# A change to a kernel

A Trainium2 kernel in raw Bass. Each change is traced through the code before it is run; then its result is given, and at the end why.

## The inputs

From the reference program:

~~~python
D_MODEL = 1024
BATCH = 1
SEQ = 256
DEPTH = 1
HEAD_DIM = 64
SB_HEADS = 8
DIL_GROUPS = ((128, 1), (512, 4), (2048, 16))
DIL_HEADS_PER_GROUP = 4
N_DIL_GROUPS = len(DIL_GROUPS)
DIL_HEADS = DIL_HEADS_PER_GROUP * N_DIL_GROUPS
SB_WIDTH = SB_HEADS * HEAD_DIM
DIL_WIDTH = DIL_HEADS * HEAD_DIM
DIL_OUT_WIDTH = DIL_HEADS_PER_GROUP * HEAD_DIM
IN_COLS = 3 * SB_WIDTH + 3 * DIL_WIDTH + 2 * D_MODEL
Q_BLOCK = 128
ROPE_THETA = 10000.0
PEER_HEADS = 8
PEER_NKEYS = 128
PEER_EXPERTS = PEER_NKEYS * PEER_NKEYS
PEER_QDIM = 256
PEER_HALF = PEER_QDIM // 2
PEER_TOPK = 16
PEER_TOKEN_CHUNK = 128
N_MOD = 6
EPS = 1e-6
PLE_DIM = 256
SGU_CHUNK = 128
SGU_GROUPS = 8
SGU_WIDTH = D_MODEL
SGU_GROUP_DIM = SGU_WIDTH // SGU_GROUPS
ATT_HEADS = 16
ATT_WIDTH = ATT_HEADS * HEAD_DIM
MOBA_BLOCK = 256
MOBA_TOPK = 3
Q_CHUNK = 64
REL_BUCKETS = 32
REL_MAX_DIST = 1024
D_FF = 4 * D_MODEL
SPLITS = (SGU_WIDTH, SGU_WIDTH, ATT_WIDTH, ATT_WIDTH, ATT_WIDTH, D_MODEL, D_MODEL)
def setup_inputs(seed=0):
    out = dict(first_inputs(seed))
    for name, value in second_inputs(seed + 1).items():
        if name != "x":
            out[name + "_2"] = value
    return out
def setup_inputs(seed=0):
    import zlib
    import numpy as np
    out = dict(_drawn_inputs(seed))
    spreads = {}
    factors = {'b_ada': 5.446,
     'g_mix': 8.0,
     'g_ffn': 6.124,
     'ln_v_g_2': 4.943,
     'ln_v_b_2': 8.0,
     'norm_ple_g_2': 26.278}
    for name, (base, spread) in spreads.items():
        noise = np.random.default_rng([zlib.crc32(name.encode()), seed]).standard_normal(out[name].shape)
        drawn = base * np.exp(spread * noise) if base else spread * noise
        out[name] = __import__('jax').numpy.asarray(drawn.astype(out[name].dtype))
    for name, factor in factors.items():
        out[name] = (out[name] * factor).astype(out[name].dtype)
    return out
~~~

## The kernel

This version passes the check below. Parts that the changes do not touch are left out, as marked.

~~~python
from contextlib import ExitStack
import numpy as np
import concourse.bass as bass
from concourse import mybir
F32 = mybir.dt.float32
U32 = mybir.dt.uint32
ALU = mybir.AluOpType
ACT = mybir.ActivationFunctionType
AX = mybir.AxisListType
P = 128
T, D = 256, 1024
TT, KC = T // P, D // P
HD = 64
# ... lines 14 to 25 left out
SCALE = HD ** -0.5
GELU_A, GELU_C = 0.044715, float(np.sqrt(2.0 / np.pi))
# ... lines 28 to 34 left out
BY_TENSOR = (2, 0, 2) + 9 * (0,)
CHUNKS = (0, 2, 1, 3) + tuple(range(4, 12))
NTH = {ch: n for n, ch in enumerate(CHUNKS)}
ARENA = 28964
BANKS = ("M0", "M1", "SA", "S0", "S1", "T0", "T1", "OT")
VECTORS = ("c", "g_mix", "g_ffn", "g_final", "norm_mix_g_2", "norm_ffn_g_2", "norm_ple_g_2", "norm_final_g_2")
STICKS = [(s, j) for lo in (0, 2) for s in ("sq", "sk") for j in (lo, lo + 1)]
FIRST = list(STICKS)
FIRST += [("sv", j) for j in range(SB_PAIRS)]
FIRST += [(s, x) for x in range(6) for s in ("dq", "dk")]
# ... lines 45 to 54 left out
WINDOW = {name: w for w, (name, _) in enumerate(GROUPS)}
# ... lines 56 to 74 left out
    by = "DVE" if by_vector(n) else "PE"
# ... lines 76 to 101 left out
SLOT, BEFORE = {}, {}
loads, held = [0] * RING, [None] * RING
order = list(range(RING))
for n, name in enumerate(FIRST):
# ... lines 106 to 122 left out
LAST = ((("ple0", 0, 512), ("ple1", 512, 1024)), (("ple0", 0, 512), ("ple1", 512, 768), ("ple1b", 768, 1024)))
class Steps:
    def __init__(self, sem):
        self.sem, self.n, self.reg, self.per, self.at = sem, 0, None, 0, 0
    def tick(self):
        self.n += 1
        return self.sem
# ... lines 130 to 136 left out
def build(nc, A, K, out):
    with ExitStack() as ctx:
        def sb(name, shape, dt=F32):
            return ctx.enter_context(nc.sbuf_tensor(name, shape, dt))
        def sem(name):
            return ctx.enter_context(nc.semaphore(name))
# ... lines 143 to 146 left out
        xT = sb("xT", [P, KC, T])
        hT = sb("hT", [P, KC, T])
        tmp = sb("tmp", [P, KC, T])
        merged = sb("merged", [P, KC, T])
        roots = sb("roots", [P, 2, T])
# ... lines 152 to 156 left out
        col = {n: vecT[:, KC * i:KC * (i + 1)] for i, n in enumerate(VECTORS)}
# ... lines 158 to 164 left out
        iota = sb("iota", [P, TOPK])[:, :]
        arena = sb("arena", [P, ARENA])
        carved = [0]
        def carve(*shape, dt=F32):
            n = int(np.prod(shape))
            ap = arena[:, carved[0]:carved[0] + n]
            carved[0] += n
            assert carved[0] <= ARENA, carved[0]
            if dt is not F32:
                ap = ap.bitcast(dt)
            if len(shape) == 2:
                ap = ap.rearrange("p (a b) -> p a b", b=shape[1])
            elif len(shape) == 3:
                ap = ap.rearrange("p (a b c) -> p a b c", b=shape[1], c=shape[2])
            return ap
        at_gate = carved[0]
        gate = carve(TT * KC, 2, P)
        qs, ks = carve(SB_PAIRS, T), carve(SB_PAIRS, T)
        vs = carve(TT, SBW)
        at_dil = carved[0]
        roped = carve(DIL_G * DIL_HP, 2, T)
        vd = carve(TT, DILW)
        osb, odl = carve(SB_PAIRS, T), carve(DIL_HP, T)
        mark = carved[0]
        zm, ez, sp = carve(2, 512), carve(2, 512), carve(2, 512)
        carved[0] = mark
# ... lines 191 to 203 stand in the diff
        dg = carve(8, P)
        mark = carved[0]
        ada_sum = carve(3, 512)
        carved[0] = mark
        qT = carve(4, P)
        s16 = carve(2, TOPK)
        i16 = carve(2, TOPK, dt=U32)
        i16f = carve(2, TOPK)
        cand, cand_w = carve(TOPK, TOPK), carve(TOPK * TOPK)
        hot = carve(2 * TOPK, TOPK)
        pos = carve(TOPK, dt=U32)
        pos_ab = carve(2, TOPK, dt=U32)
        pos_f = carve(2, TOPK)
        pick = carve(2, TOPK)
# ... lines 218 to 228 left out
        tile_merged = merged[:, 0:4, :].rearrange("p a t -> p (a t)").rearrange("p (c t) -> p c t", t=P)
        h_rows = [h_rows0, merged[:, 4:8, :].rearrange("p a t -> p (a t)")]
        row_slots = [own_rows[:, n, :] for n in range(OWN)]
        row_slots += [b[:, :, :].rearrange("p c t -> p (c t)") for b in (tmp, merged)]
        row_slots += [ring[:, n:n + 2, :, :].rearrange("p s c n -> p (s c n)") for n in range(0, VR, 2)]
        ada_slots = [arena[:, lo:lo + KC * 512].rearrange("p (c n) -> p c n", n=512)
                     for lo in (at_rows, at_rows + KC * 512, at_gate, at_dil)]
# ... lines 236 to 255 left out
        rel1 = carve(AH, T)
# ... lines 257 to 261 left out
        z2 = merged[:, 0:2, :].rearrange("p a t -> p (a t)")
        sq2 = merged[:, 2:4, :].rearrange("p a t -> p (a t)")
# ... lines 264 to 267 left out
        ps = {b: None for b in BANKS}
# ... lines 269 to 273 left out
        ps["T0"], ps["T1"] = twin[:, 0:512], twin[:, 512:1024]
        ps["OT"] = ctx.enter_context(nc.psum_tensor("ps_OT", [P, 512], F32))[:, :]
        done = {b: sem(f"done_{b}") for b in BANKS}
        free = {b: sem(f"free_{b}") for b in BANKS}
        claims = {b: 0 for b in BANKS}
        use = {}
        quarter_done = {}
        tile_in = [sem(f"tile_in{s}") for s in range(RING)]
        vec_in, ident_in, x_in, key_in, const_in, const2_in = (
            sem(n) for n in ("vec_in", "ident_in", "x_in", "key_in", "const_in", "const2_in"))
        ada_in = [sem(f"ada_in{s}") for s in range(4)]
        ada_used, ada_ready, mod_ready = sem("ada_used"), sem("ada_ready"), sem("mod_ready")
        setup_done, silu_half, silu_ready = sem("setup_done"), sem("silu_half"), sem("silu_ready")
        sq_ready = sem("sq_ready")
# ... lines 288 to 294 stand in the diff
        rows_in = [sem(f"rows_in{s}") for s in range(ROW_SLOTS)]
        dotted, v_used, v_added = sem("dotted"), sem("v_used"), sem("v_added")
        act_arg, act_tanh, wgt_ready, diag_ready = sem("act_arg"), sem("act_tanh"), sem("wgt_ready"), sem("diag_ready")
        w_used = sem("w_used")
        tables_in, mask_in, sgu_ready = sem("tables_in"), sem("mask_in"), sem("sgu_ready")
        diag2_ready, vec_a_in, vec_b_in = sem("diag2_ready"), sem("vec_a_in"), sem("vec_b_in")
        x_sum, root_3, x_mid, root_4, r4_ready = (sem(n) for n in ("x_sum", "root_3", "x_mid", "root_4", "r4_ready"))
        gelu_sq, gelu_arg, gelu_th, gelu_done = (sem(n) for n in ("gelu_sq", "gelu_arg", "gelu_th", "gelu_done"))
        ln_mean, ln_root, v_normed = sem("ln_mean"), sem("ln_root"), sem("v_normed")
        soft_max, soft_exp, soft_inverse = sem("soft_max"), sem("soft_exp"), sem("soft_inverse")
        gate_th, gate_used, merged2 = sem("gate_th"), sem("gate_used"), sem("merged2")
        x_out2, x_ff2, root_6, r6_ready = sem("x_out2"), sem("x_ff2"), sem("root_6"), sem("r6_ready")
        ple_th, ple_used, x_ple, last_sq, r7_ready = (sem(n) for n in ("ple_th", "ple_used", "x_ple", "last_sq", "r7_ready"))
        sum_ready, root_7 = sem("sum_ready"), sem("root_7")
        o_gained, o_ready = sem("o_gained"), sem("o_ready")
        rel1_in = sem("rel1_in")
        out_done = sem("out_done")
        dve_step, act_step = sem("dve_step"), sem("act_step")
        def last_tanh(lo, hi):
            return z2 if hi <= 512 else sq2[:, lo - 512:hi - 512]
# ... lines 315 to 321 left out
        def produced(name):
            bank, n = use[name]
            return done[bank], n + 1
        def emptied(name):
            bank, n = use[name]
            return free[bank], n + 1
        def released(name):
            return free[use[name][0]]
# ... lines 330 to 341 left out
        def _(pe):
            mm = nc.tensor.matmul
            projections = [0]
            def claim(bank, name):
                n = claims[bank]
                claims[bank] += 1
                use[name] = (bank, n)
                if n > 0:
                    pe.wait_ge(free[bank], n)
                return ps[bank]
            def claim_m(name):
                projections[0] += 1
                return claim(f"M{(projections[0] + 1) % 2}", name)
            def finish(m, name):
                m.then_inc(done[use[name][0]], 1)
# ... lines 357 to 360 left out
            def both_tiles(name):
                bank = claim_m(name)
                w = tile(name)
                for c in range(KC):
                    m = mm(bank[:, 0:T], w[:, c, :], hT[:, c, :], start=c == 0, stop=c == KC - 1)
                finish(m, name)
            def stick_half(i, half):
                name, b, lo = STICKS[i], ("M0", "M1", "T0", "T1")[i // 2], i % 2 * T
# ... lines 369 to 372 left out
                for c in range(4 * half, 4 * half + 4):
                    if i == 0:
                        pe.wait_ge(h_norm1, c + 1)
                    m = mm(ps[b][:, lo:lo + T], w[:, c, :], hT[:, c, :], start=i % 2 == c == 0, stop=i % 2 == 1 and c == KC - 1)
                if half == i % 2 == 1:
                    finish(m, name)
            def values(name, tt, tiles):
# ... lines 380 to 382 left out
                lo, n = SLOT[tiles[0]][0], len(tiles)
                for c in range(KC):
                    m = mm(bank[:, 0:n * P], hT[:, c, tile_tok(tt)], ring[:, lo:lo + n, c, :],
                           start=c == 0, stop=c == KC - 1)
                finish(m, name)
            def ada_columns(ch):
                bank = claim("S0" if ch in (0, 1, 10) else "S1", ("ada", ch))
                if ch < 4:
                    pe.wait_ge(ada_in[ch], 16)
                    for b in range(BY_TENSOR[ch]):
                        for c in range(KC):
                            mm(bank[:, b:b + 1], ada_slots[ch][:, c, b * P:(b + 1) * P], silu_c[:, 1, c:c + 1],
                               start=c == 0, stop=c == KC - 1)
                pe.wait_ge(ada_ready, NTH[ch] + 1)
                for b in range(BY_TENSOR[ch], 4):
                    m = mm(bank[:, b:b + 1], ada_sum[:, NTH[ch] % 3, b * P:(b + 1) * P], ones[:, 0:1],
                           start=True, stop=True)
                finish(m, ("ada", ch))
            def head_rows(hh):
                return slice(HD * (hh % 2), HD * (hh % 2) + HD)
            def stick_scores0():
# ... lines 404 to 406 left out
                banks = claim("SA", ("score0", 0)), claim("S0", ("score0", 1))
                for j in range(SB_PAIRS):
                    for g in range(2):
                        r = head_rows(g)
                        m = mm(banks[g][:, j * P:(j + 1) * P], ks[r, j, 0:P], qs[r, j, 0:P], start=True, stop=True)
                        if j == SB_PAIRS - 1:
                            finish(m, ("score0", g))
            def stick_sums0(g):
                bank = claim(f"T{g}", ("sums0", g))
                pe.wait_ge(stick_sp, g + 1)
                finish(mm(bank, tri, sp[:, g, :], start=True, stop=True), ("sums0", g))
            def stick_out0():
                bank = claim("OT", "stick0")
                pe.wait_ge(*emptied(("sv", 0)))
                for g in range(2):
                    r = head_rows(g)
                    pe.wait_ge(stick_p, g + 1)
                    for j in range(SB_PAIRS):
                        h = 2 * j + g
                        m = mm(bank[r, j * P:(j + 1) * P], vs[:, 0, h * HD:(h + 1) * HD], ez[:, g, j * P:(j + 1) * P],
                               start=True, stop=True)
                finish(m, "stick0")
            def stick_scores1(g):
                r = head_rows(g)
                for b, keys, name in (("S0", 0, "score1k0"), ("S1", 1, "score1k1")):
                    bank = claim(b, (name, g))
                    for j in range(SB_PAIRS):
                        m = mm(bank[:, j * P:(j + 1) * P], ks[r, j, tile_tok(keys)], qs[r, j, P:T], start=True, stop=True)
                    finish(m, (name, g))
            def stick_sums1(g):
                old, new = claim("SA", ("sums1k0", g)), claim("S1", ("sums1k1", g))
                pe.wait_ge(stick_sp, 2 + g + 1)
                mm(old, tri, sp[:, 0, :], start=True, stop=False)
                finish(mm(old, ones[:, :], sp[:, 1, :], start=False, stop=True), ("sums1k0", g))
                finish(mm(new, tri, sp[:, 1, :], start=True, stop=True), ("sums1k1", g))
            def stick_out1(g):
                bank = claim("OT", ("stick1", g))
                r = head_rows(g)
                pe.wait_ge(*emptied(("lsv", 1)))
                pe.wait_ge(stick_p, 2 + g + 1)
                for j in range(SB_PAIRS):
                    h = 2 * j + g
                    for keys in range(2):
# ... lines 450 to 460 stand in the diff
                bank = claim(("SA", "S0")[h], ("dil0", i, h))
                pe.wait_ge(roped_ready, pair(i, DIL_G - 1) + 1)
                r = head_rows(h)
                for g in range(DIL_G):
                    x = pair(i, g)
                    m = mm(bank[:, g * P:(g + 1) * P], roped[r, x, 0, 0:P], roped[r, x, 1, 0:P], start=True, stop=True)
                finish(m, ("dil0", i, h))
            def dil_turn0(i, h):
                bank = claim(f"T{h}", ("turn0", i, h))
                pe.wait_ge(dil_p, 2 * i + h + 1)
                for g in range(DIL_G):
                    m = nc.tensor.transpose(bank[:, g * P:(g + 1) * P], sd[:, h, g * P:(g + 1) * P], ident[:, :])
                finish(m, ("turn0", i, h))
            def dil_out0(i):
                bank = claim("OT", ("dilo0", i))
                pe.wait_ge(*emptied(("dvB", 0)))
                for h in range(2):
                    r = head_rows(h)
                    pe.wait_ge(*emptied(("turn0", i, h)))
                    for g in range(DIL_G):
                        at = (2 * g + i) * P + h * HD
                        m = mm(bank[r, 0:P], vd[:, 0, at:at + HD], pt[:, h, g * P:(g + 1) * P],
                               start=g == 0, stop=g == DIL_G - 1)
                finish(m, ("dilo0", i))
            def dil_scores1(i, h):
                low, high = claim("S0", ("dil1a", i, h)), claim("S1", ("dil1b", i, h))
                r = head_rows(h)
                for g in range(DIL_G):
                    x = pair(i, g)
                    bank = low[:, g * T:(g + 1) * T] if g < 2 else high[:, 0:T]
                    m = mm(bank, roped[r, x, 0, P:T], roped[r, x, 1, :], start=True, stop=True)
                    if g > 0:
                        finish(m, (("dil1a", "dil1b")[g - 1], i, h))
            def dil_turn1(i, h):
                pe.wait_ge(dil_p, 4 + 2 * i + h + 1)
                for part, b in enumerate(("SA", "S0")):
                    bank = claim(b, ("turn1", i, h, part))
# ... lines 498 to 500 left out
                    finish(m, ("turn1", i, h, part))
            def dil_out1(i):
                bank = claim("OT", ("dilo1", i))
                pe.wait_ge(*emptied(("dvB", 1)))
                pe.wait_ge(*emptied(("ldvA", 1)))
                for h in range(2):
# ... lines 507 to 509 left out
                    for g in range(DIL_G):
                        at = (2 * g + i) * P + h * HD
                        for keys in range(2):
                            n = 2 * g + keys
                            m = mm(bank[r, 0:P], vd[:, keys, at:at + HD], pt[:, h, n * P:(n + 1) * P],
                                   start=n == 0, stop=n == 5)
                finish(m, ("dilo1", i))
            def tile_gate(t, name):
                bank = claim_m(name)
                w = tile(name)
                for c in range(KC):
                    m = mm(bank[:, 0:P], w[:, c, :], hT[:, c, tile_tok(t)], start=c == 0, stop=c == KC - 1)
                finish(m, name)
            def branches(t, c):
# ... lines 524 to 528 left out
                for n in range(4):
                    mm(bank[:, 0:P], w[:, n, :], osb[:, n, tile_tok(t)], start=n == 0, stop=n == 3)
                for n in range(2):
                    m = mm(bank[:, P:2 * P], w[:, 4 + n, :], odl[:, n, tile_tok(t)], start=n == 0, stop=n == 1)
                finish(m, (f"br{t}", c))
            def out1(t, k):
                bank = claim_m((f"out{t}", k))
                w = tile((f"out{t}", k))
                for c in range(KC):
                    if k == 0:
                        pe.wait_ge(merged_tile, KC * t + c + 1)
                    m = mm(bank[:, 0:P], w[:, c, :], tile_merged[:, c, :], start=c == 0, stop=c == KC - 1)
                finish(m, (f"out{t}", k))
            def tile_norm(bank, name, nth):
                b = claim(bank, name)
                for c in range(KC):
                    pe.wait_ge(sq_ready, KC * nth + c + 1)
                    m = mm(b[:, 0:P], ones[:, :], squares[:, c, :], start=c == 0, stop=c == KC - 1)
                finish(m, name)
            def norm_part(c):
                pe.wait_ge(sq_ready, KC + c + 1)
                m = mm(ps["SA"][:, 0:P], ones[:, :], squares[:, c, :], start=c == 0, stop=c == KC - 1)
                if c == KC - 1:
                    finish(m, ("norm2", 0))
            def turn_rows(t, half, b):
                bank = claim(b, ("rows", t, half))
# ... lines 555 to 558 left out
                finish(m, ("rows", t, half))
            def query(u, half):
                t, h = divmod(u, NH)
                name = (f"q{u}", half)
                bank = claim_m(name) if u < NH + 2 else claim("SA", name)
                w = tile(name)
                for c in range(KC):
                    if u in (0, NH) and half == 0:
                        pe.wait_ge(h_norm2, KC * t + c + 1)
                    m = mm(bank[:, 0:P], w[:, c, :], hT[:, c, tile_tok(t)], start=c == 0, stop=c == KC - 1)
                finish(m, (f"q{u}", half))
            def scores(u):
                bank = claim("OT", ("sub", u))
                for half in range(2):
                    pe.wait_ge(*emptied((f"q{u}", half)))
                    m = mm(bank[:, half * NK:(half + 1) * NK], qT[:, 2 * (u % 2) + half, :],
                           keysT[:, 2 * head_of(u) + half, :], start=True, stop=True)
                finish(m, ("sub", u))
            def half_scores(half):
                name = ("sub", 0, half)
                bank = claim(("OT", "T0")[half], name)
                pe.wait_ge(*emptied(("q0", half)))
                finish(mm(bank[:, 0:NK], qT[:, half, :], keysT[:, half, :], start=True, stop=True), name)
            def accumulate(n):
# ... lines 583 to 587 left out
                if first:
                    claim("T0", ("y", t, 0))
                    claim("T1", ("y", t, 1))
                pe.wait_ge(diag_ready, i + 1)
                pe.wait_ge(*landed_rows(n))
                low = mm(twin[:, 0:512], dg[:, i % 8, :], down_row(n)[:, 0:512], start=first, stop=last)
                high = mm(twin[:, 512:1024], dg[:, i % 8, :], down_row(n)[:, 512:1024], start=first, stop=last)
                if last:
                    finish(low, ("y", t, 0))
                    finish(high, ("y", t, 1))
# ... lines 598 to 601 left out
            def turn_x(t, half):
                bank = claim(("S0", "S1")[half], ("xrows", t, half))
# ... lines 604 to 607 left out
                finish(m, ("xrows", t, half))
            def spread_gt2(half):
                bank = claim(("S0", "S1")[half], ("gt2", half))
                pe.wait_ge(diag2_ready, 1)
                m = mm(bank, ones[:, :], gt2_diag[:, 4 * half:4 * half + 4, :], start=True, stop=True)
                finish(m, ("gt2", half))
# ... lines 614 to 616 left out
            bank = claim("SA", "norm1")
            for c in range(KC):
                pe.wait_ge(sq_ready, c + 1)
                m = mm(bank[:, 0:T], ones[:, :], tmp[:, c, :], start=c == 0, stop=c == KC - 1)
            finish(m, "norm1")
# ... lines 622 to 624 left out
                stick_half(i, 0)
                if i == 4:
                    ada_columns(1)
            ada_columns(3)
            for i in range(len(STICKS)):
                stick_half(i, 1)
                if i == 5:
                    ada_columns(4)
            pe.wait_ge(const_in, 2 * 16)
            stick_scores0()
            values(("sv", 0), 0, [("sv", j) for j in range(SB_PAIRS)])
            stick_sums0(0)
            stick_sums0(1)
            both_tiles(("dq", 0))
# ... lines 639 to 670 stand in the diff
            ada_columns(8)
            for c in range(KC):
                tile_gate(0, ("ga", c))
                tile_gate(0, ("gb", c))
                if c == 0:
                    dil_scores0(1, 0)
                    dil_scores0(1, 1)
                elif c == 2:
                    ada_columns(9)
                    dil_turn0(1, 0)
                    dil_turn0(1, 1)
                elif c == 3:
                    dil_out0(1)
            for c in range(KC):
                branches(0, c)
            for k in range(KC):
                out1(0, k)
                if k == 1:
                    claim("SA", ("norm2", 0))
# ... lines 690 to 698 left out
            for half in range(2):
                turn_rows(0, half, f"T{half}")
# ... lines 701 to 763 left out
            def turn(t, name, sources):
                bank = claim(turned(t, turns[0]), name)
                turns[0] += 1
                for n, src in enumerate(sources):
                    m = nc.tensor.transpose(bank[:, n * P:(n + 1) * P], src, ident[:, :])
                finish(m, name)
# ... lines 770 to 772 left out
            def quarter(t, n, bank, left, first, last, name):
                w = tile((f"w{t}", n)).rearrange("p c n -> p (c n)").rearrange("p (c n) -> p c n", n=512)
                for c in range(2):
                    m = mm(bank, left[c], w[:, c, :], start=first and c == 0, stop=last and c == 1)
                if last:
                    finish(m, name)
# ... lines 779 to 783 left out
            def last_half(number):
                for name, lo, hi in LAST[1][1:]:
                    bank = claim_m((name, 1))
                    for q in range(4):
                        w = tile(("w1", number + q)).rearrange("p c n -> p (c n)").rearrange("p (c n) -> p c n", n=512)
                        for c in range(2):
                            m = mm(bank[:, 0:hi - lo], h_b[:, 2 * q + c, :], w[:, c, lo - 512:hi - 512],
                                   start=q + c == 0, stop=q + c == 4)
                    finish(m, (name, 1))
            def second_scores(t, a):
# ... lines 794 to 796 left out
                banks = claim("S0", ("s", t, a, 0)), claim("S1", ("s", t, a, 1))
                for jj in range(2):
                    for g in range(2):
                        r = head_rows(g)
                        m = mm(banks[g][:, jj * W:(jj + 1) * W], q2T[r, 2 * a + jj, :], k2T[r, 2 * a + jj, 0:W],
                               start=True, stop=True)
                        if jj == 1:
                            finish(m, ("s", t, a, g))
# ... lines 805 to 809 left out
            def second_out(t, a):
                p = (p0, p1)[t][:, a % 2, :]
                bank = claim("SA", ("o", t, a))
# ... lines 813 to 818 left out
                for g in range(2):
                    for jj in range(2):
                        i, h = 2 * g + jj, 2 * jj + g
                        at = a * 256 + h * HD
                        for keys in range(t + 1):
                            n = i * (t + 1) + keys
                            m = mm(bank[:, h * HD:(h + 1) * HD], p[:, n * P:(n + 1) * P], v_att[:, keys, at:at + HD],
                                   start=keys == 0, stop=keys == t)
                finish(m, ("o", t, a))
            def mix(t, half):
                bank = claim("SA", ("mix", t, half))
# ... lines 830 to 832 left out
                for n in range(4):
                    g = 4 * half + n
                    m = mm(bank[:, n * P:(n + 1) * P], sguT[:, g, :], sgu_v[:, g * P:(g + 1) * P], start=True, stop=True)
                finish(m, ("mix", t, half))
# ... lines 837 to 874 left out
            def second_block(t, step):
# ... lines 876 to 885 left out
                for w, (name, count) in enumerate(GROUPS):
# ... lines 887 to 939 left out
        def _(eng):
            eng.dma_start(vecT[:, :], K["vecT"]).then_inc(vec_in, 16)
            eng.dma_start(xT[:, :, :].rearrange("p c t -> p (c t)"), A["x"]).then_inc(x_in, 16)
            for dst, n in ((tri, "tri"), (stick_neg, "stick_neg")):
                eng.dma_start(dst, K[n]).then_inc(const_in, 16)
            def source(name):
# ... lines 946 to 948 left out
                if what in ("dq", "dk"):
                    i, g = divmod(n, DIL_G)
                    return w_in_v[:, 12 + 6 * ("dq", "dk").index(what) + 2 * g + i, :]
# ... lines 952 to 962 left out
            def first_tiles(lo, hi):
                for name in FIRST[lo:hi]:
# ... lines 965 to 975 left out
                    eng.wait_ge(v_added, rows["DVE"])
                elif held is None:
                    return
                elif held[0] in ("w0", "w1") and isinstance(quarter_done[held], int):
                    eng.wait_ge(w_used, quarter_done[held])
                elif held[0] in ("w0", "w1"):
                    eng.wait_ge(*produced(quarter_done[held]))
                else:
                    eng.wait_ge(*produced(last_use(held)))
            eng.wait_ge(ada_in[0], 16)
            first_tiles(0, 1)
            eng.wait_ge(ada_in[2], 16)
            first_tiles(1, 3)
            eng.wait_ge(ada_in[1], 16)
# ... lines 990 to 996 stand in the diff
            first_tiles(12, FIRST.index(("q9", 0)))
            eng.wait_ge(*produced(("out1", KC - 1)))
            eng.wait_ge(h_norm2, TT * KC)
            eng.dma_start(sgu_mask, K["sgu_mask"]).then_inc(mask_in, 16)
            eng.dma_start(sguT.rearrange("p a b -> p (a b)"), A["w_sgu_spatial_2"]).then_inc(mask_in, 16)
            eng.dma_start(pT[:, :, :].rearrange("p a b -> p (a b)"), A["p_2"]).then_inc(tables_in, 16)
            eng.dma_start(rel0.rearrange("p a b -> p (a b)"), A["rel0"]).then_inc(tables_in, 16)
            eng.dma_start(bsT, A["b_sgu_spatial_2"]).then_inc(tables_in, 16)
            eng.dma_start(vec_a, A["g_final"].partition_broadcast(P)).then_inc(vec_a_in, 16)
            eng.dma_start(vec_b, A["ln_v_g_2"].partition_broadcast(P)).then_inc(vec_b_in, 16)
            first_tiles(FIRST.index(("q9", 0)), ALONE - 12)
            for n in range(VR):
                first_tiles(ALONE + 4 + n, ALONE + 5 + n)
# ... lines 1010 to 1048 left out
        def _(act):
            st = Steps(act_step)
            F = nc.scalar.activation
            def copy(name, dst, width=T):
                act.wait_ge(*produced(name))
                F(dst, ps[use[name][0]][:, 0:width], ACT.Copy).then_inc(released(name), 1)
            def own():
                act.wait_ge(st.sem, st.now())
# ... lines 1057 to 1066 left out
            def stick_take(name, r, t):
                act.wait_ge(*produced(name))
                F(osb[r, :, tile_tok(t)], ps["OT"][r, :].rearrange("p (j t) -> p j t", t=P), ACT.Copy)\
                    .then_inc(free["OT"], 1)
            def stick_old(g):
                act.wait_ge(*produced(("score1k0", g)))
                F(zm[:, 0, :], ps["S0"], ACT.Copy, scale=SCALE).then_inc(free["S0"], 1)
# ... lines 1074 to 1093 left out
            def dil_take(t, i):
                act.wait_ge(*produced((f"dilo{t}", i)))
                F(odl[:, i, tile_tok(t)], ps["OT"][:, 0:P], ACT.Copy).then_inc(free["OT"], 1)
# ... lines 1097 to 1115 left out
            def score_take(u):
                act.wait_ge(*produced(("sub", u)))
                F(sub[:, u % 3].rearrange("p a n -> p (a n)"), ps["OT"][:, 0:2 * NK], ACT.Copy).then_inc(free["OT"], 1)
# ... lines 1119 to 1143 left out
            act.wait_ge(x_in, 16)
            for c in range(KC):
                F(tmp[:, c, :], xT[:, c, :], ACT.Square).then_inc(sq_ready, 1)
            act.wait_ge(*produced("norm1"))
            F(rt[:, :], ps["SA"][:, 0:T], ACT.Sqrt, bias=eps, scale=1.0 / D).then_inc(free["SA"], 1)
            for c in range(KC):
                if c % 4 == 0:
                    act.wait_ge(scaled, c // 4 + 1)
                F(hT[:, c, :], tmp[:, c, :], ACT.Identity, bias=mod[0][:, c:c + 1], scale=gain[:, 0, c:c + 1])\
                    .then_inc(h_norm1, 1)
            def stick_copy(i):
                copy(STICKS[i], (qs, ks)[i // 2 % 2][:, i // 4 * 2:i // 4 * 2 + 2, :].rearrange("p j t -> p (j t)"), 2 * T)
            def dil_raw(x):
                if x > 1:
# ... lines 1158 to 1163 stand in the diff
                stick_soft0(g)
            copy(("sv", 0), vs[:, 0, :], SBW)
            for g in range(2):
                stick_prob0(g)
            dil_raw(0)
            stick_take("stick0", slice(0, P), 0)
            for x in range(1, 5):
                dil_raw(x)
            for h in range(2):
                dil_expo(0, 0, h)
            dil_raw(5)
            for h in range(2):
                dil_scale(0, 0, h)
            copy(("dvA", 0), vd[:, 0, 0:512], 512)
# ... lines 1178 to 1182 left out
            for c in range(KC):
                for s, name in enumerate((("ga", c), ("gb", c))):
# ... lines 1185 to 1213 left out
            for s, (what, c) in enumerate(late_gates(-1)[0:2]):
                gate_tile(1, s, c, (what, c))
            def beside(phase, k):
# ... lines 1217 to 1221 left out
                elif at == (-1, 9):
                    stick_take(("stick1", 0), slice(0, HD), 1)
# ... lines 1224 to 1228 left out
                elif at == (0, 5):
                    stick_take(("stick1", 1), slice(HD, P), 1)
# ... lines 1231 to 1300 left out
            def root(src, dst, signal, bias):
                F(col2[:, dst:dst + 1], col2[:, src:src + 1], ACT.Sqrt, bias=bias, scale=1.0 / D).then_inc(signal, 1)
# ... lines 1303 to 1314 left out
            def scaled_copy(name, t, dst):
                act.wait_ge(*produced((name, t)))
                F(dst, ps[use[(name, t)][0]], ACT.Copy, scale=col2[:, R4:R4 + 1]).then_inc(released((name, t)), 1)
            def turned(name, dst):
                act.wait_ge(*produced(name))
                F(dst, ps[use[name][0]].rearrange("p (c t) -> p c t", t=P), ACT.Copy).then_inc(released(name), 1)
# ... lines 1321 to 1451 left out
            def ple_tanh(t, part):
                name, lo, hi = LAST[t][part]
                act.wait_ge(r6_ready, t + 1)
                act.wait_ge(*produced((name, t)))
                F(last_tanh(lo, hi), ps[use[(name, t)][0]][:, 0:hi - lo], ACT.Tanh, scale=col2[:, R6H:R6H + 1])\
# ... lines 1457 to 1459 left out
            def last_squares(t, part):
                _, lo, hi = LAST[t][part]
                act.wait_ge(x_ple, 2 * t + part + 1)
                square_sum(t, x_tok[:, t, lo:hi], v_att[:, 1, lo:hi], X7_SQ + part).then_inc(last_sq, 1)
            def second_block(t, step):
# ... lines 1465 to 1474 left out
                for w, (name, count) in enumerate(GROUPS):
# ... lines 1476 to 1508 left out
        def _(dve):
            st = Steps(dve_step)
            V = nc.vector
            def own():
                dve.wait_ge(st.sem, st.now())
            def ada_chunk(ch):
                lo = BY_TENSOR[ch] * P
                a = ada_sum[:, NTH[ch] % 3, lo:]
# ... lines 1517 to 1520 left out
                for c in range(KC):
                    w = slot[:, c, lo:]
# ... lines 1523 to 1540 left out
            def masked(n):
                return stick_neg.unsqueeze(1).broadcast_to([P, n, P])
# ... lines 1543 to 1553 left out
            def stick_less0(g):
                dve.wait_ge(*produced(("sums0", g)))
                V.tensor_tensor(zm[:, g, :], zm[:, g, :], ps[f"T{g}"], ALU.subtract).then_inc(released(("sums0", g)), 1)
# ... lines 1557 to 1564 left out
                dve.wait_ge(*emptied(("score1k1", g)))
                dve.sem_inc(stick_z, 1)
            def stick_soft1(g):
                dve.wait_ge(stick_ln, 2 + g + 1)
                V.scalar_tensor_tensor(sp, zm, 0.0, ez, ALU.max, ALU.add).then_inc(stick_sp, 1)
            def stick_less1(g):
                dve.wait_ge(*produced(("sums1k0", g)))
                V.tensor_tensor(zm[:, 0, :], zm[:, 0, :], ps["SA"], ALU.subtract).then_inc(released(("sums1k0", g)), 1)
                dve.wait_ge(*produced(("sums1k1", g)))
                V.tensor_tensor(zm[:, 1, :], zm[:, 1, :], ps["S1"], ALU.subtract).then_inc(released(("sums1k1", g)), 1)
                dve.wait_ge(*emptied(("sums1k0", g)))
                dve.wait_ge(*emptied(("sums1k1", g)))
                dve.sem_inc(stick_d, 1)
            def turn_pair(x):
# ... lines 1579 to 1591 stand in the diff
                dve.wait_ge(*produced(("dil0", i, h)))
                V.scalar_tensor_tensor(sd[:, h, 0:384], bank[:, 0:384], SCALE, dil_neg[:, 0:384], ALU.mult, ALU.add)\
                    .then_inc(released(("dil0", i, h)), 1)
                dve.wait_ge(*emptied(("dil0", i, h)))
                V.tensor_reduce(dil_neg_max[:, h:h + 1], sd[:, h, 0:384], AX.X, ALU.max, negate=True).then_inc(dil_max, 1)
            def dil_mask1(i, h):
                for part, (name, lo, hi) in enumerate((("dil1a", 0, 512), ("dil1b", 512, 768))):
                    dve.wait_ge(*produced((name, i, h)))
                    V.scalar_tensor_tensor(sd[:, h, lo:hi], ps[f"S{part}"][:, 0:hi - lo], SCALE,
                                           dil_neg[:, 384 + lo:384 + hi], ALU.mult, ALU.add)\
                        .then_inc(released((name, i, h)), 1)
                dve.wait_ge(*emptied(("dil1a", i, h)))
                dve.wait_ge(*emptied(("dil1b", i, h)))
                V.tensor_reduce(dil_neg_max[:, h:h + 1], sd[:, h, 0:768], AX.X, ALU.max, negate=True).then_inc(dil_max, 1)
# ... lines 1606 to 1631 left out
            def tile_scale(t):
                tile_inverse(("norm2", t), t)
                for half in range(2):
                    cs = slice(4 * half, 4 * half + 4)
                    V.tensor_tensor(squares[:, cs, :], xT[:, cs, tile_tok(t)],
                                    rstd[:, tile_tok(t)].unsqueeze(1).broadcast_to([P, 4, P]), ALU.mult).then_inc(scaled, 1)
# ... lines 1638 to 1653 left out
            def route_best(u):
                own()
                V.tensor_copy(i16f, i16).then_inc(st.tick(), 1)
                V.tensor_tensor(cand, s16[:, 0, :].unsqueeze(2).broadcast_to([P, TOPK, TOPK]),
                                s16[:, 1, :].unsqueeze(1).broadcast_to([P, TOPK, TOPK]), ALU.add).then_inc(st.tick(), 1)
                top16(best[:, u % 2, :], pos, cand.rearrange("p a b -> p (a b)"), cand_w)
            def route_index(u):
# ... lines 1661 to 1667 left out
                V.tensor_tensor(hot, pos_f.rearrange("p a k -> p (a k)").unsqueeze(2).broadcast_to([P, 2 * TOPK, TOPK]),
                                iota.unsqueeze(1).broadcast_to([P, 2 * TOPK, TOPK]), ALU.is_equal).then_inc(st.tick(), 1)
                own()
                for half in range(2):
                    part = hot[:, half * TOPK:(half + 1) * TOPK, :]
                    V.tensor_tensor(part, part, i16f[:, half, :].unsqueeze(1).broadcast_to([P, TOPK, TOPK]), ALU.mult)\
# ... lines 1674 to 1718 left out
            def norm_half(half):
                cs = slice(4 * half, 4 * half + 4)
                V.tensor_tensor(tmp[:, cs, :], xT[:, cs, :], rstd[:, :].unsqueeze(1).broadcast_to([P, 4, T]), ALU.mult)\
# ... lines 1722 to 1733 left out
            norm_half(1)
            ada_chunk(1)
            ada_bias(1)
            ada_chunk(3)
            ada_bias(3)
            gain_half(1)
            dve.wait_ge(const_in, 2 * 16)
            ada_chunk(4)
            ada_bias(4)
            for g in range(2):
                stick_mask0(g)
            for g in range(2):
                stick_soft0(g)
            for g in range(2):
# ... lines 1748 to 1754 stand in the diff
            turn_pair(2)
            ada_bias(6)
            ada_chunk(7)
            turn_pair(3)
            dve.wait_ge(*emptied("stick0"))
            for h in range(2):
                dil_mask0(0, h)
            for h in range(2):
                dil_inverse(0, 0, h)
            turn_pair(4)
            ada_bias(7)
            ada_chunk(8)
            turn_pair(5)
            ada_bias(8)
# ... lines 1769 to 1792 left out
            def beside(phase, k):
# ... lines 1794 to 1826 left out
                elif at == (6, 13):
                    dve.wait_ge(mask_in, 2 * 16)
                    V.tensor_tensor(sguT, sguT, sgu_mask.unsqueeze(1).broadcast_to([P, KC, P]), ALU.mult)\
# ... lines 1830 to 1903 left out
            def turned(name, dst, gains):
                dve.wait_ge(*produced(name))
                V.tensor_tensor(dst, ps[use[name][0]].rearrange("p (c t) -> p c t", t=P),
                                gains.unsqueeze(2).broadcast_to([P, 4, P]), ALU.mult).then_inc(released(name), 1)
            def half_turned(name, t, half, dst, gains):
                cs = slice(4 * half, 4 * half + 4)
                turned((name, t, half), dst[:, cs, :], col[gains][:, cs])
            def both_turned(name, t, dst, gains):
                for half in range(2):
                    half_turned(name, t, half, dst, gains)
# ... lines 1914 to 1962 left out
            def second_take(t, a):
# ... lines 1964 to 1966 left out
                V.tensor_tensor(y_b[:, a * 256:(a + 1) * 256].rearrange("p (h d) -> p h d", d=HD),
                                ps["SA"][:, 0:256].rearrange("p (h d) -> p h d", d=HD),
                                soft_inv[:, 4 * a:4 * a + 4].unsqueeze(2).broadcast_to([P, 4, HD]), ALU.mult)\
# ... lines 1970 to 2014 left out
            def ple_add(t, part):
                _, lo, hi = LAST[t][part]
                th, xs = last_tanh(lo, hi), x_tok[:, t, lo:hi]
                dve.wait_ge(ple_th, 2 * t + part + 1)
                dve.wait_ge(*emptied((f"plp{lo // 512}", t)))
                V.scalar_tensor_tensor(th, th, 1.0, ple[:, lo:hi], ALU.add, ALU.mult).then_inc(st.tick(), 1)
# ... lines 2021 to 2094 left out
            def second_block(t, step):
# ... lines 2096 to 2109 left out
                for w, (name, count) in enumerate(GROUPS):
# ... lines 2111 to 2116 left out
                for part in range(1, len(LAST[t])):
                    ple_add(t, part)
                    if part == len(LAST[t]) - 1:
                        _, lo, hi = LAST[t][part]
                        dve.wait_ge(x_ple, 2 * t + part + 1)
                        V.scalar_tensor_tensor(v_att[:, 1, lo:hi], x_tok[:, t, lo:hi], 1.0, x_tok[:, t, lo:hi], ALU.mult, ALU.mult,
# ... lines 2123 to 2134 left out
            places = iter(range(LEAD + QUARTERS))
            def gather_step():
                place = next(places)
                if has_turn(place):
                    gather_turn(NH * TOPK + place)
            def no_step():
                pass
            second_block(0, gather_step)
            second_block(1, no_step)
def shape_constants():
    f = np.float32
    p, t = np.arange(P), np.arange(T)
    half = HD // 2
    inv = (f(10000.0) ** (-np.arange(half, dtype=f) / f(half))).astype(f)
# ... lines 2149 to 2161 stand in the diff
    ok = [[(d >= 0) & (d <= w) & (d % r == 0) for w, r in zip(DIL_WIN, DIL_RATE)] for d in (dist0, dist1)]
    K["dil_neg"] = np.concatenate([np.where(m, 0, NEG) for part in ok for m in part], 1).astype(f)
    K["sgu_mask"] = (p[:, None] <= p[None, :]).astype(f)
    K["iota"] = np.broadcast_to(np.arange(TOPK), (P, TOPK)).astype(f)
    return {n: np.ascontiguousarray(a) for n, a in K.items()}
def rel_index():
    d = (P + np.arange(P))[:, None] - np.arange(T)[None, :]
    n = np.maximum(d, 0)
    f = np.float32
    exact = NBUCK // 2
    large = exact + (np.log(np.maximum(n, exact).astype(f) / f(exact)) / f(np.log(1024 / exact)) * f(exact)).astype(np.int32)
    bucket = np.where(n < exact, n, np.minimum(large, NBUCK - 1))
    return np.where(d >= 0, bucket, NBUCK)
def column_tiles(w, width=P):
# ... lines 2176 to 2180 left out
def lay_out(inputs):
    x = {n: np.asarray(v) for n, v in inputs.items()}
    vectors = [x[n].reshape(KC, P) for n in VECTORS] + [x.pop("b_ada")[0].reshape(6 * KC, P)]
    vec = np.concatenate(vectors, 0).T
# ... lines 2185 to 2188 left out
    x["x"] = x["x"][0].reshape(T, KC, P).transpose(2, 1, 0).reshape(P, KC * T)
    x["peer_uv"] = np.concatenate([x.pop("peer_u")[0], x.pop("peer_v")[0]], 1)
    x["p_2"] = x["p_2"][0, 0].reshape(T, 2, P).transpose(2, 1, 0).reshape(P, 2 * T)
    x["peer_keys"] = x["peer_keys"][0].transpose(3, 0, 1, 2).reshape(P, 2 * NH * NK)
    x["w_sgu_spatial_2"] = x["w_sgu_spatial_2"][0].transpose(2, 0, 1).reshape(P, KC * P)
    table = np.concatenate([x.pop("rel_bias_2"), np.full((1, AH), NEG, np.float32)], 0)
    rel = table[rel_index()].transpose(0, 2, 1)
    x["rel0"] = rel[:, :, P:].reshape(P, AH * P)
    x["rel1"] = rel.reshape(P, AH * T)
    x["b_sgu_spatial_2"] = x["b_sgu_spatial_2"][0].T
# ... lines 2199 to 2203 left out
    x["w_br"] = column_tiles(np.concatenate([x.pop("w_sb_o")[0], x.pop("w_dil_o")[0]], 0))
# ... lines 2205 to 2210 left out
    x["w_second"] = np.concatenate(parts, 0)
    return x, vec
def kernel(**inputs):
# ... lines 2214 to 2216 left out
    arrays, A, K = {}, {}, {}
    laid, vec = lay_out(inputs)
    for name, value in laid.items():
        arrays[f"in_{name}"] = np.ascontiguousarray(value)
        A[name] = nc.dram_tensor(f"in_{name}", arrays[f"in_{name}"].shape, F32, kind="ExternalInput").ap()
    constants = shape_constants()
    constants["vecT"] = vec
    for name, value in constants.items():
        arrays[f"const_{name}"] = np.ascontiguousarray(value)
        K[name] = nc.dram_tensor(f"const_{name}", value.shape, F32, kind="ExternalInput").ap()
    out = nc.dram_tensor("out", (1, T, D), F32, kind="ExternalOutput").ap()
    build(nc, A, K, out)
    r = run(nc, [arrays], core_ids=[0])
    return r.results[0]["out"]
~~~

## The check

Each version is built for the chip and then run in the instruction-level simulator with its race detector on. The run must end, and the outputs must be finite and agree with the reference within bounds. A version can fail by a data race, a semaphore race, a deadlock, NaN or inf, wrong values, a read of memory that it has not written, or a refusal by the build. The simulator fills memory that was never written with NaN and refuses most reads of bytes that still belong to an earlier tile.

## Change 1, to the kernel above

~~~diff
--- before.py
+++ after.py
@@ -191,13 +191,14 @@
         sd, pt = carve(2, 768), carve(2, 768)
         stick_neg = carve(P)
         dil_neg = carve(DIL_G * 384)
-        tri, rot = carve(P), carve(P)
+        tri = carve(P)
         mark = carved[0]
         cosT, sinT = carve(T), carve(T)
         carved[0] = mark
         branch = carve(2, 2 * P)
         raw = tmp[:, 0:4, :].rearrange("p (a s) t -> p a s t", s=2)
         rope_a, rope_b = tmp[:, 4:6, :], tmp[:, 6:8, :]
+        swapped = merged[:, 4:8, :].rearrange("p (a s) t -> p a s t", s=2)
         at_rows = carved[0]
         own_rows = carve(OWN, 2 * D)
         h_rows0 = carve(D)
@@ -288,7 +289,7 @@
         scaled, h_norm1, h_norm2 = sem("scaled"), sem("h_norm1"), sem("h_norm2")
         stick_z, stick_e, stick_ln, stick_sp, stick_d, stick_p = (
             sem(n) for n in ("stick_z", "stick_e", "stick_ln", "stick_sp", "stick_d", "stick_p"))
-        roped_ready = sem("roped_ready")
+        roped_ready, swapped_in = sem("roped_ready"), sem("swapped_in")
         dil_max, dil_exp, dil_inv, dil_p = sem("dil_max"), sem("dil_exp"), sem("dil_inv"), sem("dil_p")
         merged_tile, x_out1 = sem("merged_tile"), sem("x_out1")
         idx_ready, best_ready, gate_exp = sem("idx_ready"), sem("best_ready"), sem("gate_exp")
@@ -450,11 +451,6 @@
                         m = mm(bank[r, j * P:(j + 1) * P], vs[:, keys, h * HD:(h + 1) * HD],
                                ez[:, keys, j * P:(j + 1) * P], start=keys == 0, stop=keys == 1)
                 finish(m, ("stick1", g))
-            def rotate(x):
-                for s, kind in enumerate(("dq", "dk")):
-                    bank = claim(f"T{s}", ("rot", x, s))
-                    pe.wait_ge(*emptied((kind, x)))
-                    finish(mm(bank[:, 0:T], rot, raw[:, x % 2, s, :], start=True, stop=True), ("rot", x, s))
             def pair(i, g):
                 return DIL_G * i + g
             def dil_scores0(i, h):
@@ -639,32 +635,25 @@
             both_tiles(("dk", 0))
             stick_out0()
             ada_columns(5)
-            pe.wait_ge(const2_in, 5 * 16)
             both_tiles(("dq", 1))
             both_tiles(("dk", 1))
-            rotate(0)
             both_tiles(("dq", 2))
             both_tiles(("dk", 2))
-            rotate(1)
             both_tiles(("dq", 3))
             both_tiles(("dk", 3))
-            rotate(2)
             ada_columns(6)
             both_tiles(("dq", 4))
             both_tiles(("dk", 4))
-            rotate(3)
             pe.wait_ge(ident_in, 16)
             dil_scores0(0, 0)
             dil_scores0(0, 1)
             both_tiles(("dq", 5))
             both_tiles(("dk", 5))
-            rotate(4)
             ada_columns(7)
             four, two = [("dv", n) for n in range(4)], [("dv", n) for n in (4, 5)]
             values(("dvA", 0), 0, four)
             dil_turn0(0, 0)
             values(("dvB", 0), 0, two)
-            rotate(5)
             dil_turn0(0, 1)
             values(("dvB", 1), 1, two)
             dil_out0(0)
@@ -990,7 +979,7 @@
             first_tiles(3, 6)
             eng.wait_ge(ada_in[3], 16)
             first_tiles(6, 12)
-            for dst, n in ((rot, "rot"), (cosT, "cos"), (sinT, "sin"), (dil_neg, "dil_neg"), (iota, "iota")):
+            for dst, n in ((cosT, "cos"), (sinT, "sin"), (dil_neg, "dil_neg"), (iota, "iota")):
                 eng.dma_start(dst, K[n]).then_inc(const2_in, 16)
             eng.dma_start(ident[:, :], K["ident"]).then_inc(ident_in, 16)
             eng.dma_start(keysT[:, :, :].rearrange("p a b -> p (a b)"), A["peer_keys"]).then_inc(key_in, 16)
@@ -1158,6 +1147,11 @@
                     act.wait_ge(roped_ready, x - 1)
                 copy(("dq", x), raw[:, x % 2, 0, :])
                 copy(("dk", x), raw[:, x % 2, 1, :])
+                act.wait_ge(*emptied(("dq", x)))
+                act.wait_ge(*emptied(("dk", x)))
+                for lo in range(0, P, HD // 2):
+                    to = lo + HD // 2 if lo % HD == 0 else lo - HD // 2
+                    act.dma_start(swapped[to:to + HD // 2, x % 2], raw[lo:lo + HD // 2, x % 2]).then_inc(swapped_in, 16)
             for i in range(0, len(STICKS), 2):
                 stick_copy(i)
             for g in range(2):
@@ -1579,13 +1573,13 @@
                 if x > 0:
                     dve.wait_ge(roped_ready, x)
                 for s in range(2):
-                    dve.wait_ge(*produced(("rot", x, s)))
-                    V.tensor_tensor(rope_b[:, s, :], ps[f"T{s}"][:, 0:T], sinT, ALU.mult).then_inc(free[f"T{s}"], 1)
+                    dve.wait_ge(*emptied((("dq", "dk")[s], x)))
                 V.tensor_tensor(rope_a, raw[:, x % 2], cosT.unsqueeze(1).broadcast_to([P, 2, T]), ALU.mult)\
                     .then_inc(st.tick(), 1)
-                own()
-                for s in range(2):
-                    dve.wait_ge(*emptied(("rot", x, s)))
+                dve.wait_ge(swapped_in, 4 * 16 * (x + 1))
+                V.tensor_tensor(rope_b, swapped[:, x % 2], sinT.unsqueeze(1).broadcast_to([P, 2, T]), ALU.mult)\
+                    .then_inc(st.tick(), 1)
+                own()
                 V.tensor_tensor(roped[:, x], rope_a, rope_b, ALU.add).then_inc(roped_ready, 1)
             def dil_mask0(i, h):
                 bank = ps[use[("dil0", i, h)][0]]
@@ -1748,7 +1742,7 @@
                 stick_less0(g)
             ada_chunk(5)
             ada_bias(5)
-            dve.wait_ge(const2_in, 5 * 16)
+            dve.wait_ge(const2_in, 4 * 16)
             turn_pair(0)
             ada_chunk(6)
             turn_pair(1)
@@ -2149,13 +2143,7 @@
     ang = (t.astype(f)[:, None] * inv[None, :]).astype(f)
     K = {"ident": np.eye(P, dtype=f), "tri": (p[:, None] >= p[None, :]).astype(f),
          "cos": np.cos(ang).astype(f).T[p % half], "sin": np.sin(ang).astype(f).T[p % half]}
-    rot = np.zeros((P, P), f)
-    for j in range(P):
-        if j % HD < half:
-            rot[j + half, j] = -1
-        else:
-            rot[j - half, j] = 1
-    K["rot"] = rot
+    K["sin"] *= np.where(p % HD < half, -1, 1).astype(f)[:, None]
     before = np.where(p[:, None] < p[None, :], 0, NEG)
     K["stick_neg"] = before.astype(f)
     dist0, dist1 = p[:, None] - p[None, :], P + p[:, None] - t[None, :]
~~~

### Trace

1. Hunks in order.
- Arena: `rot` (128 floats) is no longer carved, and what follows moves down by 128. `swapped` is a view of `merged[:, 4:8, :]` with shape [128, 2, 2, 256].
- Semaphores: `swapped_in` is new.
- PE: `rotate` and its six calls are gone, and with them claims on T0/T1 and the `const2_in` wait.
- Loads: `rot` is gone, so four DMAs raise `const2_in`.
- ACT `dil_raw`: two own-engine waits, then four DMAs of 32 partitions from `raw` to `swapped`, each adding 16 to `swapped_in`.
- DVE `turn_pair`: reads `swapped` in SBUF instead of T0/T1, and waits `swapped_in`. The start-up wait becomes `4 * 16`.
- Constants: `rot` goes, and `sin` gets a sign.

2. Arena. The first layout shrinks by 512 bytes per partition, so it still fits in `arena`. `ada_slots` uses `at_rows`, `at_gate` and `at_dil`, which are computed from `carved[0]`, so the views move together. `branch` still shares bytes with `cosT, sinT` as before. No fixed offset into the arena is printed.

3. Are the bytes of `swapped` free while the pairs run? `h_rows[1]` is `merged[:, 4:8]`, `row_slots` includes all of `merged`, and `z2`/`sq2` take parts 0 to 3. `turn_rows`, the row gathers and the second block come after the pair phase. `tile_merged` takes only `merged[:, 0:4]`. The printed lines show no overlap in the pair phase. The scratch of `ada_chunk` (lines 1523 to 1540) is left out, so nothing is claimed about it.

4. Arithmetic. The old matmul gave, for output row j with j % 64 < 32, -raw[j+32], and otherwise raw[j-32]. The new loop has lo = 0, 32, 64, 96. At lo = 0, `to` = 32; at lo = 32, `to` = 0; at 64, 96; at 96, 64. So swapped[0:32] = raw[32:64] and swapped[32:64] = raw[0:32]. The sign is -1 where p % 64 < 32 and +1 elsewhere, applied to `sin`. The cosine table repeats with period 32 and is unchanged. The product matches the old one. `sin` comes from an advanced-index result, so the in-place multiply is on a float32 array of its own. Values agree when the data has landed.

5. Operands. The DMAs go SBUF to SBUF from the ACT queue with equal dtypes and no transpose; partitions come from dim 0 alone, with [32, 2, 256] on both sides. The DVE op takes two SBUF inputs, `swapped` and `sinT`, both starting at partition 0, with output `rope_b` of shape [128, 2, 256]. All of this is legal.

6. Removed waits. The PE's `const2_in` wait guarded `rot`, which has no reader left. DVE reads `cosT`, `sinT` and later `dil_neg` after `const2_in` 64, which is the full total of four DMAs, so that wait cannot be met early. T0/T1 claims are counted in `claims`, so after `("sums0", g)` the next claim of T{g} is `("turn0", 0, g)`, and it waits for the release in `stick_less0`. Each dropped claim takes its release with it, so the counts stay equal and no deadlock arises from them.

7. Source of the DMAs. `copy` writes `raw[:, x % 2]`, and its increments go to the M bank's `free`. The two `emptied` waits make ACT hold the DMA issue until both copies have completed. That closes read-before-write on `raw`. DVE has its own `emptied` waits for `raw`.

8. Counting `swapped_in`. For x = 0 ACT issues four DMAs, total 64. DVE waits `4 * 16 * (x + 1)` = 64. Can anything else have raised the semaphore by then? ACT goes on to `stick_take`, then `dil_raw(1)`. Its guard is `if x > 1:`, with `act.wait_ge(roped_ready, x - 1)`, so at x = 1 it waits on nothing from DVE's pair work. It needs only `produced(("dq", 1))` and `produced(("dk", 1))`. PE issues those projections directly after `ada_columns(5)`, and no rotate or DVE rope stands between. Nothing makes ACT wait for the first four transfers to land either. So the x = 1 DMAs, another 64, may be in flight while DVE stands at 64.

9. Is that harmless because the queue is one queue? The Trainium skill's DMA page says no: a DMA spreads over up to 16 SDMA engines which post +1 each independently, completion is not FIFO per issuing engine, and two DMAs in flight on one semaphore let a wait pass before the earlier one has fully landed. Here the slowest dim is 32, so k = 16. An engine that has finished its parts of x = 0 can add parts of x = 1 while another still owes a part of x = 0. A reading of 64 therefore does not mean that the x = 0 set is complete.

10. Middle trip. At x = 2 ACT waits `roped_ready` >= 1, which `turn_pair(0)` raises. DVE in `turn_pair(1)` waits 128, yet the x = 2 DMAs may already be issued, as `roped_ready` is 1. So increments up to 192 are possible at a wait for 128. The same holds at x = 3 and x = 4. At x = 5 the wait is 384, the full total of 24 DMAs, and only that one is unambiguous. Five of six waits can be met by the wrong increments.

11. Consequences downstream. Re-use of slot 0 at x = 2 is guarded by `roped_ready` 1, itself behind the unsound wait on 64, so the reads of `swapped[:, 0]` and the rewrite of `raw[:, 0]` rest on it too. If the counts were exact, both would be ordered: `own()` covers `rope_a` and `rope_b` before the add, and `roped_ready` follows the add. The start-of-turn wait on `roped_ready` x covers rewriting `rope_a` and `rope_b`. The data hazards are thus consequences of the semaphore fault rather than separate ones.

12. Does the change serialize ACT and DVE into a cycle? ACT waits only for itself and an older `roped_ready`; DVE waits for DMAs already issued. PE needs M banks that ACT frees in `copy`, before the DMA. No cycle is found.

13. Weighing. Space, operands, arithmetic and counts for deadlock hold. What fails is one shared semaphore with intermediate thresholds over DMAs of two pairs in flight at once, first at `dve.wait_ge(swapped_in, 4 * 16 * (x + 1))` with x = 0. The values could well come out right in the simulator's timing, but the detector is on. The forecast is a semaphore race.

Verdict before the run: it fails with a semaphore race (chance of passing: 7 in 100).

### Result

The version failed with a semaphore race.

~~~text
SemaphoreRace: DVE (I-8006) waits for semaphore $155 swapped_in >= 64, which can be met by Activation (I-6105) (incremented it to 16), Activation (I-6106) (incremented it to 32), Activation (I-6107) (incremented it to 48), Activation (I-6108) (incremented it to 64) and also by Activation (I-6107) (incremented it to 48), Activation (I-6108) (incremented it to 64), Activation (I-6117) (incremented it to 80), Activation (I-6118) (incremented it to 96): on hardware the wait may pass after either.
~~~

## Trying a fix

Step 8 found this fault. Activation's I-6105 to I-6108 are pair 0's four transfers, ending at 64; I-6117 and I-6118 are likely pair 1's first two, at 80 and 96. They can replace I-6105 and I-6106 in DVE's wait, I-8006. Each slot needs its own semaphore.

~~~diff
--- before.py
+++ after.py
@@ -290,5 +290,5 @@
         stick_z, stick_e, stick_ln, stick_sp, stick_d, stick_p = (
             sem(n) for n in ("stick_z", "stick_e", "stick_ln", "stick_sp", "stick_d", "stick_p"))
-        roped_ready, swapped_in = sem("roped_ready"), sem("swapped_in")
+        roped_ready, swapped_in = sem("roped_ready"), [sem(f"swapped_in{s}") for s in range(2)]
         dil_max, dil_exp, dil_inv, dil_p = sem("dil_max"), sem("dil_exp"), sem("dil_inv"), sem("dil_p")
         merged_tile, x_out1 = sem("merged_tile"), sem("x_out1")
@@ -1152,5 +1152,5 @@
                 for lo in range(0, P, HD // 2):
                     to = lo + HD // 2 if lo % HD == 0 else lo - HD // 2
-                    act.dma_start(swapped[to:to + HD // 2, x % 2], raw[lo:lo + HD // 2, x % 2]).then_inc(swapped_in, 16)
+                    act.dma_start(swapped[to:to + HD // 2, x % 2], raw[lo:lo + HD // 2, x % 2]).then_inc(swapped_in[x % 2], 16)
             for i in range(0, len(STICKS), 2):
                 stick_copy(i)
@@ -1577,5 +1577,5 @@
                 V.tensor_tensor(rope_a, raw[:, x % 2], cosT.unsqueeze(1).broadcast_to([P, 2, T]), ALU.mult)\
                     .then_inc(st.tick(), 1)
-                dve.wait_ge(swapped_in, 4 * 16 * (x + 1))
+                dve.wait_ge(swapped_in[x % 2], 4 * 16 * (x // 2 + 1))
                 V.tensor_tensor(rope_b, swapped[:, x % 2], sinT.unsqueeze(1).broadcast_to([P, 2, T]), ALU.mult)\
                     .then_inc(st.tick(), 1)
~~~

Each slot now counts 64, 128, 192. Before pair x reuses a slot, `act.wait_ge(roped_ready, x - 1)` follows DVE's wait for pair x - 2, so no increment of the next use can meet it. One more semaphore is needed, and no arena space. The remaining risk is a second fault in left-out lines, such as another use of `merged[:, 4:8, :]` during the pairs, that the first fault hid. Chance of passing: 82 in 100.

The patched version passed the check.

The pass confirms that one count for each half of `swapped` closes the reported race, and that no fault behind it, such as one over `merged[:, 4:8, :]`, stops this check. It does not confirm behaviour on a chip, where the patched version was not run. The patch cures the fault: it adds no wait, gives up no overlap and keeps the whole change. The printed lines show no other place to mend.

## Why change 1 failed

The deciding rule is in the Trainium skill's DMA page: issue order does not order completions, so a shared count does not say whose increments filled it. An increment that a wait does not count is safe when it is ordered after that wait or after the increments that the wait counts, and pair 1's were ordered after neither. A chip could be harmed too: the page reports stale data from two DMAs sharing a semaphore. In the original kernel the swap was a matmul, counted through `done`, with no DMA.

The trace in hindsight. Steps 8 and 9 decided it. Step 2 is loose: `at_gate` and `at_dil` are taken before the place of `rot` and do not move; of the three only `at_rows` does, by 128 floats, which does no harm. Step 12 says that ACT waits only for itself and `roped_ready`, but each `copy` also waits for PE's `produced`; no cycle follows: the one wait of PE for `roped_ready` among these projections, in `dil_scores0`, needs only pairs 0 to 2, whose projections PE has issued before it. Step 12 also says that DVE waits for DMAs already issued, but DVE can reach its wait before ACT has issued them, which does no harm. The recounts in step 10 hold: 24 DMAs give 384, and the waits of the other five pairs are ambiguous. Step 3 left the scratch of `ada_chunk` open because its lines are not printed. The patched version keeps the same views, operands, sign and removed `rotate` calls, so its pass supports steps 3 to 7, and the absence of a cycle in step 12, in the simulator. The consequences in step 11 for `raw` and `swapped` were not run as separate failures.

To carry over. When groups of DMAs count on one semaphore, check for each intermediate threshold whether the next group can be issued before that wait passes and before the earlier group's increments have all arrived. If it can, the wait does not prove that the earlier group has landed.
